# A change to a kernel

A Trainium2 kernel in raw Bass. Each change is traced through the code before it is run; then its result is given, and at the end why.

## The inputs

From the reference program:

~~~python
D_MODEL = 1024
BATCH = 1
SEQ = 512
DEPTH = 1
CHUNK = 64
Q_BLOCK = 128
N_HEADS = 8
HEAD_DIM = 64
ATTN_WIDTH = N_HEADS * 2 * HEAD_DIM
POOL_WINDOWS = (2, 4, 8, 16)
POOL_GROUP = 128
N_POOL_GROUPS = len(POOL_WINDOWS)
POOL_WIDTH = N_POOL_GROUPS * POOL_GROUP
IN_WIDTH = 3 * ATTN_WIDTH + POOL_WIDTH
N_BRANCHES = 2
N_BUCKETS = 32
MAX_DISTANCE = 128
MEM_LEN = 256
X_HEADS = 4
X_HEAD_DIM = D_MODEL // X_HEADS
N_EXPERTS = 32
TOP_K = 4
D_FF = D_MODEL
SWIGLU_ALPHA = 1.702
SWIGLU_LIMIT = 7.0
MOE_BLOCK = 128
EPS = 1e-6
kernel_name = "hybrid_diffattn_pool_moe_chunk_causal"
_drawn_inputs = setup_inputs
def setup_inputs(seed: int = 0) -> dict:
    key = jax.random.key(seed)
    ks = iter(jax.random.split(key, 40))
    L = DEPTH
    f32 = jnp.float32
    def nrm(shape, scale):
        return jax.random.normal(next(ks), shape, f32) * scale
    def gain(shape):
        return 1.0 + nrm(shape, 0.05)
    return {
        "x": nrm((BATCH, SEQ, D_MODEL), 1.0),
        "mem": nrm((BATCH, MEM_LEN, D_MODEL), 1.0),
        "norm_mix_g": gain((L, D_MODEL)),
        "w_in": nrm((L, D_MODEL, IN_WIDTH), D_MODEL ** -0.5),
        "lambda_q1": nrm((L, HEAD_DIM), 0.1),
        "lambda_k1": nrm((L, HEAD_DIM), 0.1),
        "lambda_q2": nrm((L, HEAD_DIM), 0.1),
        "lambda_k2": nrm((L, HEAD_DIM), 0.1),
        "rel_bias": nrm((N_BUCKETS, N_HEADS), 0.5),
        "subln_g": gain((L, 2 * HEAD_DIM)),
        "w_attn_up": nrm((L, ATTN_WIDTH, D_MODEL), ATTN_WIDTH ** -0.5),
        "pool_mix": nrm((L, N_POOL_GROUPS, POOL_GROUP, POOL_GROUP), POOL_GROUP ** -0.5),
        "pool_scale": 1.0 + nrm((L, POOL_WIDTH), 0.1),
        "w_pool_up": nrm((L, POOL_WIDTH, D_MODEL), POOL_WIDTH ** -0.5),
        "w_gate": nrm((L, D_MODEL, N_BRANCHES * D_MODEL), D_MODEL ** -0.5),
        "b_gate": nrm((L, N_BRANCHES * D_MODEL), 0.1),
        "w_out": nrm((L, D_MODEL, D_MODEL), D_MODEL ** -0.5),
        "norm_x_g": gain((L, D_MODEL)),
        "norm_mem_g": gain((L, D_MODEL)),
        "w_xq": nrm((L, D_MODEL, D_MODEL), D_MODEL ** -0.5),
        "w_xkv": nrm((L, D_MODEL, 2 * D_MODEL), D_MODEL ** -0.5),
        "w_xo": nrm((L, D_MODEL, D_MODEL), D_MODEL ** -0.5),
        "norm_ffn_g": gain((L, D_MODEL)),
        "w_router": nrm((L, D_MODEL, N_EXPERTS), D_MODEL ** -0.5),
        "b_router": nrm((L, N_EXPERTS), 0.01),
        "w_gu": nrm((L, N_EXPERTS, D_MODEL, 2 * D_FF), D_MODEL ** -0.5),
        "b_gu": nrm((L, N_EXPERTS, 2 * D_FF), 0.01),
        "w_down": nrm((L, N_EXPERTS, D_FF, D_MODEL), D_FF ** -0.5),
        "b_down": nrm((L, N_EXPERTS, D_MODEL), 0.01),
        "final_norm_g": gain((D_MODEL,)),
    }
def setup_inputs(seed=0):
    import zlib
    import numpy as np
    out = dict(_drawn_inputs(seed))
    spreads = {}
    factors = {'norm_x_g': 4.396, 'b_gu': 8.0, 'b_down': 8.0}
    for name, (base, spread) in spreads.items():
        noise = np.random.default_rng([zlib.crc32(name.encode()), seed]).standard_normal(out[name].shape)
        drawn = base * np.exp(spread * noise) if base else spread * noise
        out[name] = __import__('jax').numpy.asarray(drawn.astype(out[name].dtype))
    for name, factor in factors.items():
        out[name] = (out[name] * factor).astype(out[name].dtype)
    return out
~~~

## The kernel

This version passes the check below. Parts that the changes do not touch are left out, as marked.

~~~python
import math
from contextlib import ExitStack
import concourse.bass as bass
from concourse import mybir
from concourse.alu_op_type import AluOpType as ALU
F32 = mybir.dt.float32
F32R = mybir.dt.float32r
BF16 = mybir.dt.bfloat16
I32 = mybir.dt.int32
U32 = mybir.dt.uint32
ACT = mybir.ActivationFunctionType
AX = mybir.AxisListType
P = 128
D = 1024
KT = D // P
T = 512
TT = T // P
HEADS = 8
HD = 64
WINDOWS = (2, 4, 8, 16)
PAD = 16
CHUNK = 64
MEM = 256
XH = 4
E = 32
TOPK = 4
CAP = 96
EXTRA = T * TOPK // CAP
BLOCKS = E + EXTRA + 1
EPS = 1e-6
LAM_INIT = 0.8 - 0.6 * math.exp(0.0)
RELW = 640
NEG = -1e30
LIMIT = 7.0
ALPHA = 1.702
RING = 4
RAWS = 6
QTS = (0, 3, 1, 2)
UW = 2048
KB = 1024
SB0 = 16512
GROUPS = [("u", 1, 2, "dve"), ("q", 2, 2, "act"), ("k", 2, 2, "act"), ("v", 2, 2, "act"),
# ... lines 43 to 48 left out
    def __init__(self, name, c, index, first_unit, units, emptier, order):
        self.name, self.c, self.index = name, c, index
        self.first_unit, self.units = first_unit, units
        self.end_unit = first_unit + units
        self.emptier = emptier
        self.emptied = order + 1
        self.bank = 4 * (index % 2)
def plan_chunks():
    chunks, unit, emptied = [], 0, {"act": 0, "dve": 0}
    for name, n, units, emptier in GROUPS:
        for _ in range(n):
            c = sum(ch.name == name for ch in chunks)
            chunks.append(Chunk(name, c, len(chunks), unit, units, emptier, emptied[emptier]))
            unit += units
            emptied[emptier] += 1
    return chunks, unit
CHUNKS, DENSE_UNITS = plan_chunks()
assert DENSE_UNITS % RING == 0
OF = {name: [c for c in CHUNKS if c.name == name] for name, *_ in GROUPS}
VEC_ROWS = (("norm_mix_g", 8), ("norm_x_g", 8), ("norm_mem_g", 8), ("norm_ffn_g", 8), ("b_gate", 16),
            ("pool_scale", 4), ("subln_g", 1))
def bucket(rel):
    n = abs(rel)
    large = min(8 + sum(n * n >= 64 * 2 ** j for j in range(1, 9)), 15)
    return (16 if rel > 0 else 0) + (n if n < 8 else large)
def bucket_runs():
    runs = []
    for c in range(RELW):
        b = bucket(c - (T - 1))
        if runs and runs[-1][0] == b:
            runs[-1][2] = c + 1
        else:
            runs.append([b, c, c + 1])
    return runs
BUCKET_RUNS = bucket_runs()
def vec_column(name):
    at = 0
    for n, rows in VEC_ROWS:
        if n == name:
            return at
        at += rows
    raise KeyError(name)
def build(nc, A, out):
    with ExitStack() as ctx:
        def at(name, kb, shape, dt=F32):
            return nc.alloc_sbuf_tensor_at(name, shape, dt, offset=SB0 + int(kb * KB))
        small_at = [204 * KB]
        def small(name, shape, dt=F32):
            size = 4 if dt != BF16 else 2
            for n in shape[1:]:
                size *= n
            here = small_at[0]
            small_at[0] += (size + 31) // 32 * 32
            assert SB0 + small_at[0] <= 229344, name
            return nc.alloc_sbuf_tensor_at(name, shape, dt, offset=SB0 + here)
        def sem(name):
            return ctx.enter_context(nc.semaphore(name))
# ... lines 106 to 129 left out
        X = at("X", 160, [P, TT, D])
# ... lines 131 to 152 left out
        bias3 = at("bias3", 176, [96, 3 * D], BF16)
        btmp = at("btmp", 184, [96, 3 * D], BF16)
        junk_ffn = at("junk_ffn", 192, [P, D])
        gain_ffn = at("gain_ffn", 128, [P, D])
        gain_out = at("gain_out", 132, [P, D])
        xg = at("xg", 96, [CAP, D])
        xhi = at("xhi", 100, [P, KT, CAP], F32R)
        xlo = at("xlo", 104, [P, KT, CAP], F32R)
        glu = at("glu", 108, [CAP, D])
        sig = at("sig", 112, [CAP, D])
        lin = at("lin", 116, [CAP, D])
        hid = at("hid", 120, [CAP, D])
        ahi = at("ahi", 124, [P, KT, CAP], F32R)
        alo = at("alo", 136, [P, KT, CAP], F32R)
        ybuf = at("ybuf", 140, [CAP, D])
        added = at("added", 0, [P, TT, D])
        mark = at("mark", 183.0625, [1, 2])
# ... lines 170 to 185 left out
        def later(name, shape, dt=F32):
            size = 4 if dt != BF16 else 2
            for n in shape[1:]:
                size *= n
            here = late[0]
            late[0] += (size + 31) // 32 * 32
            return nc.alloc_sbuf_tensor_at(name, shape, dt, offset=SB0 + here)
        sel_gu = at("sel_gu", 182, [3 * E, CAP], BF16)
        sel_dn = at("sel_dn", 182.25, [3 * E, CAP], BF16)
        pick = at("pick", 182.5, [96, E], BF16)
        idx_cur = at("idx_cur", 182.75, [CAP, 1], I32)
        ycur = at("ycur", 183, [CAP, 2], I32)
# ... lines 198 to 200 left out
        ctl = at("ctl", 183.5, [1, EXTRA + 1], I32)
        entry = at("entry", 183.875, [P, TT * TOPK, 2], I32)
        tokf = at("tokf", 183.6875, [P, TT])
        first_idx = at("first_idx", 183.75, [CAP, 2], I32)
        logit = later("logit", [P, TT, E])
        top8 = later("top8", [P, TT, 8])
        topi = later("topi", [P, TT, 8], U32)
# ... lines 208 to 227 left out
        over_base = at("over_base", 148.5, [P, E])
        iota_j = at("iota_j", 148.75, [P, EXTRA])
        iota_s = at("iota_s", 150, [P, CAP])
        first_sel = at("first_sel", 140, [P, 2, TT, CAP])
        brt = at("brt", 149, [P, E])
        esum = at("esum", 149.25, [P, 2, TT])
        biasrep = at("biasrep", 152, [P, HEADS, RELW])
# ... lines 235 to 240 left out
        ps = ctx.enter_context(nc.psum_tensor("ps", [P, 8, 512], F32))
        hf_rows = nc.dram_tensor("hf_rows", [T + CAP, D], F32, kind="Internal").ap()
        slot_table = nc.dram_tensor("slot_table", [CAP * BLOCKS, 2], I32, kind="Internal").ap()
        moe_rows = nc.dram_tensor("moe_rows", [T + CAP, D], F32, kind="Internal").ap()
        bias_rows = nc.dram_tensor("bias_rows", [HEADS, P, RELW], F32, kind="Internal").ap()
        raw_landed = [sem(f"raw_landed{i}") for i in range(RAWS)]
        hi_done, lo_done, unit_used = sem("hi_done"), sem("lo_done"), sem("unit_used")
# ... lines 248 to 277 left out
        rlT_ps, rlT_ready = sem("rlT_ps"), sem("rlT_ready")
        first_sel_ready, first_ps, first_ready = sem("first_sel_ready"), sem("first_ps"), sem("first_ready")
        zeros_ready = sem("zeros_ready")
        idx_copied, gathered, x_turned, x_hi, x_ready = (
            sem(n) for n in ("idx_copied", "gathered", "x_turned", "x_hi", "x_ready"))
        sel_gu_ready, sel_dn_ready, gu_biased, dn_biased = (
            sem(n) for n in ("sel_gu_ready", "sel_dn_ready", "gu_biased", "dn_biased"))
        glu_ready, gu_read, sig_ready, t_ready, hid_ready, a_turned, a_hi, a_ready = (
            sem(n) for n in ("glu_ready", "gu_read", "sig_ready", "t_ready", "hid_ready", "a_turned",
# ... lines 287 to 292 left out
        NORM_X, NORM_MEM, NORM_HX, NORM_FFN, NORM_OUT = range(5)
        SQ_BEFORE = {NORM_X: 0, NORM_MEM: TT, NORM_HX: TT + 2, NORM_FFN: 2 * TT + 2}
        W = {"q": (A["w_in"][0], 0), "k": (A["w_in"][0], D), "v": (A["w_in"][0], 2 * D), "u": (A["w_in"][0], 3 * D),
# ... lines 296 to 298 left out
        UNITS = [(ch, h) for ch in CHUNKS for h in range(ch.units)]
        MAIN, TAIL = DENSE_UNITS - 4, DENSE_UNITS
        STEPS = HEADS * TT
        def landed(u):
            return 16 * (u // RING + 1)
        def moe_landed(m):
            dense_loads = DENSE_UNITS // RING if m % RAWS < RING else 0
            return 16 * (dense_loads + m // RAWS + 1)
# ... lines 307 to 311 left out
            def dense_unit(u):
                ch, half = UNITS[u]
                w, col = W[ch.name]
                if u >= RING:
                    sp.wait_ge(lo_done, u - RING + 1)
                src = w[half * 512:half * 512 + 512, col + ch.c * 512:col + ch.c * 512 + 512]
                dst = raw[:, u % RING, :].rearrange("p (k n) -> p k n", k=4)
                sp.dma_start(dst, src.rearrange("(k p) n -> p k n", p=P)).then_inc(raw_landed[u % RING], 16)
            for u in range(DENSE_UNITS):
                dense_unit(u)
            def gate_up_unit(e, k, m, lo_value=None):
                src = A["w_gu"][0][bass.ds(e, 1), k * P:(k + 1) * P, :].rearrange("a p n -> p (a n)")
                if lo_value is not None:
                    sp.wait_ge(lo_done, lo_value)
                sp.dma_start(raws[m % RAWS], src).then_inc(raw_landed[m % RAWS], 16)
            def down_unit(e, j, m, lo_value):
                src = A["w_down"][0][bass.ds(e, 1), 2 * j * P:(2 * j + 2) * P, :].rearrange(
                    "a (k p) n -> p (a k) n", p=P)
                sp.wait_ge(lo_done, lo_value)
                sp.dma_start(raws[m % RAWS].rearrange("p (k n) -> p k n", k=2), src
                             ).then_inc(raw_landed[m % RAWS], 16)
# ... lines 333 to 363 left out
        def _(pool):
# ... lines 365 to 424 left out
            g.iota(tokf[:, :], [[P, TT]], base=0, channel_multiplier=1,
                   allow_small_or_imprecise_dtypes=True).then_inc(late_const, 1)
            g.iota(iota_s[:, :], [[1, CAP]], base=0, channel_multiplier=0,
                   allow_small_or_imprecise_dtypes=True).then_inc(late_const, 1)
            g.memset(pick[:, :], 1.0).then_inc(const_step, 1)
            for n in range(3):
                pool.wait_ge(const_step, 4 + n)
# ... lines 432 to 435 left out
            pool.dma_start(slot_table.rearrange("(s b) a -> s (b a)", b=BLOCKS), empty[:, :, :].rearrange("s b a -> s (b a)")
                           ).then_inc(table_zeroed, 16)
            def gather(block_column, copied, turned_before):
                pool.wait_ge(table_in, 16)
                pool.wait_ge(x_turned, turned_before)
                g.tensor_copy(idx_cur[:, :], slots[:, bass.ds(block_column, 1), 0]).then_inc(idx_copied, 1)
                pool.wait_ge(rows_zeroed, 16 * (TT + 2))
                pool.wait_ge(hf_stored, 16 * TT)
                pool.wait_ge(idx_copied, copied)
                g.indirect_dma_start(out=xg[:, :], out_offset=None, in_=hf_rows,
                                     in_offset=bass.IndirectOffsetOnAxis(ap=idx_cur[:, :], axis=0)
                                     ).then_inc(gathered, 16)
            def select(sel, e, ready, biased=None, used=None):
                pool.wait_ge(const_step, 7)
                if used is not None:
                    pool.wait_ge(biased, used)
                g.tensor_copy(sel[:, :], pick[:, bass.ds(e, 1)].broadcast_to([3 * E, CAP])).then_inc(ready, 1)
            def add_rows(block_column, ready, before=None):
                if before is not None:
                    pool.wait_ge(y_added, before)
                g.tensor_copy(ycur[:, :], slots[:, bass.ds(block_column, 1), :].rearrange("s b a -> s (b a)")
                              ).then_inc(ycur_ready, 1)
                pool.wait_ge(rows_zeroed, 16 * (TT + 2))
                pool.wait_ge(y_copied, ready)
                pool.wait_ge(ycur_ready, ready)
                g.tensor_tensor(mark[:, 0:1], ident[0:1, 0:1], ident[0:1, 1:2], ALU.add)
                g.indirect_dma_start(out=moe_rows, out_offset=bass.IndirectOffsetOnAxis(ap=ycur[:, 0:1], axis=0),
                                     in_=ybuf[:, :], in_offset=None, compute_op=ALU.add).then_inc(y_added, 16)
            def gather_first(e):
                pool.wait_ge(first_ready, e + 1)
                g.indirect_dma_start(out=xg[:, :], out_offset=None, in_=hf_rows,
                                     in_offset=bass.IndirectOffsetOnAxis(ap=first_idx[:, e:e + 1], axis=0)
                                     ).then_inc(gathered, 16)
            select(sel_gu, 0, sel_gu_ready)
            select(sel_dn, 0, sel_dn_ready)
            pool.wait_ge(hf_stored, 16 * TT)
            gather_first(0)
            pool.wait_ge(x_turned, 1)
            gather_first(1)
            select(sel_gu, 1, sel_gu_ready, gu_biased, 1)
            pool.wait_ge(table_zeroed, 16)
            pool.wait_ge(dest_ready, 1)
            pool.wait_ge(gate_ready, 1)
            for n in range(TT * TOPK):
                g.indirect_dma_start(
                    out=slot_table, out_offset=bass.IndirectOffsetOnAxis(ap=dest[:, n:n + 1], axis=0),
                    in_=entry[:, n, :], in_offset=None).then_inc(table_filled, 16)
            pool.wait_ge(table_filled, 16 * TT * TOPK)
            pool.dma_start(slots[:, :, :].rearrange("s b a -> s (b a)"), slot_table.rearrange("(s b) a -> s (b a)", b=BLOCKS)
                           ).then_inc(table_in, 16)
            gather(2, 1, 2)
            select(sel_dn, 1, sel_dn_ready, dn_biased, 1)
            select(sel_gu, 2, sel_gu_ready, gu_biased, 2)
            gather(3, 2, 3)
# ... lines 490 to 511 left out
        def _(act):
            s = nc.scalar
            prepared = [0]
            def prep(u):
                act.wait_ge(raw_landed[u % RING], landed(u))
                if u >= RING:
                    act.wait_ge(unit_used, u - RING + 1)
                s.activation(whi[:, u % RING, :], raw[:, u % RING, :], ACT.Copy).then_inc(hi_done, 1)
            def prep_to(end):
                while prepared[0] < min(end, DENSE_UNITS + RING):
                    prep(prepared[0])
                    prepared[0] += 1
            def squares(which, tiles, src, junk):
                for t in tiles:
                    if t > 0:
                        act.wait_ge(sq_done, SQ_BEFORE[which] + t)
                    s.activation(junk, src(t), ACT.Square, accum_out=stat[:, which, t:t + 1]).then_inc(sq_done, 1)
            def turn_evac(turn, base, hi, gcol):
                for k in range(KT):
                    act.wait_ge(turned, KT * turn + k + 1)
                    s.activation(hi[:, k, :], ps[:, (base + k) % 8, :], ACT.Copy, scale=vecT[:, gcol + k:gcol + k + 1]
                                 ).then_inc(turn_hi, 1)
            def read_chunk(ch, tile, last=4, extra=None, held_back=0):
                act.wait_ge(unit_used, ch.end_unit)
                if extra:
                    act.wait_ge(*extra)
                for i in range(last):
                    ins = tile(i, ps[:, ch.bank + i, :])
                ins.then_inc(act_emptied, 1)
                prep_to(ch.end_unit + RING - held_back)
# ... lines 542 to 610 left out
            def gate1_evac(ch):
                read_chunk(ch, lambda i, b: s.activation(
                    gate1[:, 4 * ch.c + i, :], b, ACT.Sigmoid,
                    bias=vecT[:, bg + 8 + 4 * ch.c + i:bg + 8 + 4 * ch.c + i + 1]))
# ... lines 615 to 642 left out
            def cross_out(h):
                for j in range(2):
                    act.wait_ge(xo_ps, 2 * h + j + 1)
                    s.activation(oThi[:, 2 * h + j, :], ps[:, 4 + j, :], ACT.Copy).then_inc(xo_hi, 1)
# ... lines 647 to 669 left out
            for t in range(TT):
                act.wait_ge(hf_ready, t + 1)
                act.dma_start(hf_rows[t * P:(t + 1) * P, :], hf_tile[t]).then_inc(hf_stored, 16)
            for k in range(KT):
                act.wait_ge(hfT_ps, k + 1)
                s.activation(hfT[:, k, :], ps[:, (OF["xo"][0].bank + k) % 8, :], ACT.Copy).then_inc(hfT_ready, 1)
            act.wait_ge(rlT_ps, 1)
            s.activation(logitT[:, :], ps[0:E, OF["xo"][0].bank, :], ACT.Copy).then_inc(rlT_ready, 1)
            prep_to(DENSE_UNITS + RING)
            act.wait_ge(top_sub, 1)
            s.activation(gatew[:, :], gatew[:, :], ACT.Exp).then_inc(top_exp, 1)
            def hi(m, raw_value, used_value):
                act.wait_ge(raw_landed[m % RAWS], raw_value)
                act.wait_ge(unit_used, used_value)
                s.activation(whi[:, m % RING, :], raws[m % RAWS], ACT.Copy).then_inc(hi_done, 1)
            def gate(i1):
                act.wait_ge(glu_ready, i1)
                s.activation(sig[:, :], glu[:, :], ACT.Sigmoid, scale=ALPHA).then_inc(sig_ready, 1)
            def x_part(i1):
                act.wait_ge(x_turned, i1)
                s.activation(xhi[:, :, :], ps[:, 6:8, :].rearrange("p b (k n) -> p (b k) n", n=P)[:, :, 0:CAP], ACT.Copy
                             ).then_inc(x_hi, 1)
            def a_part(i1):
                act.wait_ge(a_turned, i1)
                s.activation(ahi[:, :, :], ps[:, 6:8, :].rearrange("p b (k n) -> p (b k) n", n=P)[:, :, 0:CAP], ACT.Copy
                             ).then_inc(a_hi, 1)
            def weigh(i1, used_value):
                act.wait_ge(ycur_ready, i1)
                act.wait_ge(unit_used, used_value)
                s.activation(ybuf[:, :], ps[0:CAP, 4:6, :].rearrange("p b n -> p (b n)"), ACT.Copy, scale=ycur[:, 1:2].bitcast(F32)
                             ).then_inc(y_copied, 1)
            U = DENSE_UNITS
            x_part(1)
            for j in range(4, 12):
                if j == 11:
                    gate(1)
                    x_part(2)
                hi(j, moe_landed(j), U + j - RING + 1)
            def block(i, last=False):
                for j in range(4, 12):
                    if j == 7:
                        a_part(i + 0)
                    hi(j + 8, 32 * i + (moe_landed(j + 8) - 32), 12 * i + (MAIN + j - RING + 1))
                gate(i + 1)
                x_part(i + 2)
                for j in range(12, 16):
                    if last and j == 13:
                        a_part(i + 1)
                    hi(j + 8, 32 * i + (moe_landed(j + 8) - 32), 12 * i + (MAIN + j - RING + 1))
                weigh(i + 0, 12 * i + (MAIN + 12))
# ... lines 720 to 742 left out
        def _(dve):
# ... lines 744 to 746 left out
            def link(ins):
                links[0] += 1
                ins.then_inc(chain, 1)
                dve.wait_ge(chain, links[0])
            def prep_to(end):
                while prepared[0] < min(end, DENSE_UNITS + RING):
                    u = prepared[0]
                    dve.wait_ge(hi_done, u + 1)
                    v_.tensor_tensor(wlo[:, u % RING, :], raw[:, u % RING, :], whi[:, u % RING, :].bitcast(F32),
                                     ALU.subtract).then_inc(lo_done, 1)
                    prepared[0] += 1
            def rstd(sums, width):
                n = sums.shape[-1]
                y, t = newton[:, 0, 0:n], newton[:, 1, 0:n]
                link(v_.tensor_scalar(sums, sums, 1.0 / width, EPS, ALU.mult, ALU.add))
                link(v_.tensor_scalar(y.bitcast(I32), sums.bitcast(I32), -0.5, float(0x5F3759DF), ALU.mult, ALU.add))
                for step in range(3):
                    link(v_.scalar_tensor_tensor(out=t, in0=y, scalar=-0.5, in1=y, op0=ALU.mult, op1=ALU.mult))
                    link(v_.tensor_tensor(t, t, sums, ALU.mult))
                    link(v_.scalar_tensor_tensor(out=sums if step == 2 else y, in0=t, scalar=1.5, in1=y, op0=ALU.add,
                                                 op1=ALU.mult))
            def norm(which, tiles, dst, src):
                dve.wait_ge(sq_done, SQ_BEFORE[which] + tiles[-1] + 1)
                rstd(stat[:, which, tiles[0]:tiles[-1] + 1], D)
                for t in tiles:
                    v_.tensor_scalar(dst(t), src(t), stat[:, which, t:t + 1], None, ALU.mult).then_inc(norm_ready, 1)
            def turn_evac(turn, base, hi, lo, gcol, ks=range(KT)):
                for k in ks:
                    dve.wait_ge(turn_hi, KT * turn + k + 1)
                    v_.scalar_tensor_tensor(out=lo[:, k, :], in0=ps[:, (base + k) % 8, :], scalar=vecT[:, gcol + k:gcol + k + 1],
                                            in1=hi[:, k, :].bitcast(F32), op0=ALU.mult, op1=ALU.subtract
                                            ).then_inc(turn_lo, 1)
# ... lines 779 to 913 left out
            def residual(half, ch, first_done, count):
                if half == 0:
                    dve.wait_ge(first_done, count)
                else:
                    dve.wait_ge(unit_used, ch.end_unit)
                for i in range(2):
                    x = X[:, 2 * half + i, :]
                    ins = v_.tensor_tensor(x, ps[:, ch.bank + 2 * i:ch.bank + 2 * i + 2, :].rearrange(
                        "p b n -> p (b n)"), x, ALU.add)
                ins.then_inc(dve_emptied, 1)
# ... lines 924 to 930 left out
            def cross_out(h):
                for j in range(2):
                    dve.wait_ge(xo_hi, 2 * h + j + 1)
                    v_.tensor_tensor(oTlo[:, 2 * h + j, :], ps[:, 4 + j, :], oThi[:, 2 * h + j, :].bitcast(F32),
                                     ALU.subtract).then_inc(xo_lo, 1)
# ... lines 936 to 956 left out
            link(v_.tensor_tensor(braw[:, :], braw[:, :], btmp[:, :], ALU.subtract))
            v_.tensor_copy(bias3[2 * E:3 * E, :], braw[2 * E:3 * E, :]).then_inc(bias3_ready, 1)
            dve.wait_ge(gains_in, 48)
            for half in range(2):
# ... lines 961 to 969 left out
            def lo(m, hi_value):
                dve.wait_ge(hi_done, hi_value)
                v_.tensor_tensor(wlo[:, m % RING, :], raws[m % RAWS], whi[:, m % RING, :].bitcast(F32),
                                 ALU.subtract).then_inc(lo_done, 1)
            def x_part(i1):
                dve.wait_ge(x_hi, i1)
                v_.tensor_tensor(xlo[:, :, :], ps[:, 6:8, :].rearrange("p b (k n) -> p (b k) n", n=P)[:, :, 0:CAP],
                                 xhi[:, :, :].bitcast(F32), ALU.subtract).then_inc(x_ready, 1)
            def a_part(i1):
                dve.wait_ge(a_hi, i1)
                v_.tensor_tensor(alo[:, :, :], ps[:, 6:8, :].rearrange("p b (k n) -> p (b k) n", n=P)[:, :, 0:CAP],
                                 ahi[:, :, :].bitcast(F32), ALU.subtract).then_inc(a_ready, 1)
            def gate(i1, used_value):
                dve.wait_ge(unit_used, used_value)
                v_.tensor_scalar(glu[:, :], ps[0:CAP, 0:2, :].rearrange("p b n -> p (b n)"), LIMIT, None, ALU.min
                                 ).then_inc(glu_ready, 1)
                v_.tensor_scalar(lin[:, :], ps[0:CAP, 2:4, :].rearrange("p b n -> p (b n)"), LIMIT, -LIMIT, ALU.min,
                                 ALU.max).then_inc(gu_read, 1)
                dve.wait_ge(glu_ready, i1)
                dve.wait_ge(gu_read, i1)
                v_.scalar_tensor_tensor(out=lin[:, :], in0=lin[:, :], scalar=1.0, in1=glu[:, :], op0=ALU.add,
                                        op1=ALU.mult).then_inc(t_ready, 1)
                dve.wait_ge(t_ready, i1)
                dve.wait_ge(sig_ready, i1)
                v_.tensor_tensor(hid[:, :], lin[:, :], sig[:, :], ALU.mult).then_inc(hid_ready, 1)
            dve.wait_ge(rl_ps, 1)
# ... lines 996 to 1004 left out
            v_.tensor_tensor(gw, top8[:, :, 0:TOPK], top8[:, :, 0:1].broadcast_to([P, TT, TOPK]),
                             ALU.subtract).then_inc(top_sub, 1)
            link(v_.tensor_copy(topif[:, :, :], topi[:, :, 0:TOPK]))
            dve.wait_ge(late_const, 7)
# ... lines 1009 to 1015 left out
            dve.wait_ge(rank_ps, 1)
            link(v_.tensor_copy(rank[:, :, :], ps[:, 1, 0:TT * E].rearrange("p (t e) -> p t e", t=TT)))
            dve.wait_ge(hf_stored, 16 * TT)
            for e in range(2):
                for t in range(TT):
                    v_.tensor_scalar(first_sel[:, e, t, :], iota_s[:, :], rank[:, t, e:e + 1], chosen[:, t, e:e + 1],
                                     ALU.is_equal, ALU.mult).then_inc(first_sel_ready, 1)
            for e in range(2):
                dve.wait_ge(first_ps, e + 1)
                v_.tensor_copy(first_idx[:, e:e + 1], ps[0:CAP, 3 + e, 0:1]).then_inc(first_ready, 1)
            dve.wait_ge(count_ps, 1)
            for i in range(2):
                v_.memset(extra[i][:, 0:16], 0.0)
            link(v_.tensor_copy(counts[:, :], ps[:, 5, 0:E]))
            own = base
            link(v_.tensor_scalar(own[:, :], counts[:, :], float(CAP), None, ALU.is_gt))
            for j in range(2, (T - 1) // CAP + 1):
                link(v_.scalar_tensor_tensor(out=own[:, :], in0=counts[:, :], scalar=float(j * CAP), in1=own[:, :],
# ... lines 1034 to 1067 left out
            v_.tensor_tensor(entry[:, :, 1].bitcast(F32).rearrange("p (t k) -> p t k", t=TT), gw,
                             esum[:, 1, :].unsqueeze(2).broadcast_to([P, TT, TOPK]), ALU.mult).then_inc(gate_ready, 1)
            link(v_.tensor_tensor(tail_le[:, :, :], upto[:, 16:].unsqueeze(1).broadcast_to([P, EXTRA, E]),
                                  iota_j[:, :].unsqueeze(2).broadcast_to([P, EXTRA, E]), ALU.is_le))
# ... lines 1072 to 1074 left out
            v_.tensor_copy(ctl[0:1, :], ctlf[0:1, :]).then_inc(ctl_ready, 1)
            U = DENSE_UNITS
            for j in range(4, 12):
                if j == 10:
                    gate(1, U + 8)
                    x_part(2)
                lo(j, U + j + 1)
            def block(i, last=False):
                for j in range(4, 12):
                    if j == 7:
                        a_part(i + 0)
                    lo(j + 8, 12 * i + (MAIN + j + 1))
                gate(i + 1, 12 * i + (MAIN + 8))
                x_part(i + 2)
                for j in range(12, 16):
                    if last and j == 13:
                        a_part(i + 1)
                    lo(j + 8, 12 * i + (MAIN + j + 1))
# ... lines 1093 to 1116 left out
        def _(pe):
            t_ = nc.tensor
            def split_product(dst, first, second, start, stop):
                t_.matmul(dst, first[0], second[0], start=start, stop=False)
                t_.matmul(dst, first[0], second[1], start=False, stop=False)
                return t_.matmul(dst, first[1], second[0], start=False, stop=stop)
            def free_banks(ch):
                if ch.index >= 2:
                    old = CHUNKS[ch.index - 2]
                    pe.wait_ge(act_emptied if old.emptier == "act" else dve_emptied, old.emptied)
# ... lines 1127 to 1169 left out
            def turn(base, src, ready, before, done, second=None):
                for pair in range(2):
                    for k0 in (0, KT // 2):
                        if pair == 0 and k0 and second is not None:
                            pe.wait_ge(*second)
                        for t in (2 * pair, 2 * pair + 1):
                            pe.wait_ge(ready, before + t + 1)
                            for k in range(k0, k0 + KT // 2):
                                tr = t_.transpose(ps[:, (base + k) % 8, t * P:(t + 1) * P],
                                                  src[t][:, k * P:(k + 1) * P], ident[:, :])
                                if t == TT - 1:
                                    tr.then_inc(done, 1)
# ... lines 1182 to 1201 left out
            def logits(st):
                h, qt = st // TT, QTS[st % TT]
                n = P * (qt + 1)
                if st >= 2:
                    pe.wait_ge(z_ready, 2 * (st - 1))
                for m in range(2):
                    mm = t_.matmul(ps[:, 2 * (st % 2) + m, 0:n], qa[m * HD:(m + 1) * HD, h, qt * P:(qt + 1) * P],
                                   kT[m * HD:(m + 1) * HD, h, 0:n], start=True, stop=True)
                mm.then_inc(logits_ps, 1)
# ... lines 1211 to 1270 left out
            def cross_logits(st):
                h, qt = st // TT, st % TT
                if st >= 2:
                    pe.wait_ge(xexp, st - 1)
                for j in range(2):
                    mm = t_.matmul(ps[:, st % 2, 0:MEM], qxT[:, 2 * h + j, qt * P:(qt + 1) * P], kxT[:, 2 * h + j, :],
                                   start=j == 0, stop=j == 1)
                mm.then_inc(xl_ps, 1)
# ... lines 1279 to 1308 left out
            ROUTER, TURNED = OF["xo"][0].bank, OF["xo"][0].bank + 1
            for k in range(KT):
                pe.wait_ge(hfT_ready, k + 1)
                mm = t_.matmul(ps[0:E, ROUTER, :], wr[:, k, :], hfT[:, k, :], start=k == 0, stop=k == KT - 1)
            mm.then_inc(rlT_ps, 1)
            pe.wait_ge(rlT_ready, 1)
            for t in range(TT):
# ... lines 1316 to 1320 left out
                    t_.matmul(ps[:, 1, t * E:(t + 1) * E], ones[:, :], chosenb[:, b, :], start=b == 0, stop=False)
                mm = t_.matmul(ps[:, 1, t * E:(t + 1) * E], lower[:, :], chosenb[:, t, :], start=t == 0, stop=True)
            mm.then_inc(rank_ps, 1)
            for e in range(2):
                for t in range(TT):
                    pe.wait_ge(first_sel_ready, TT * e + t + 1)
                    mm = t_.matmul(ps[0:CAP, 3 + e, 0:1], first_sel[:, e, t, :], tokf[:, t:t + 1], start=t == 0,
                                   stop=t == TT - 1)
                mm.then_inc(first_ps, 1)
            for t in range(TT):
                mm = t_.matmul(ps[:, 5, 0:E], ones[:, :], chosenb[:, t, :], start=t == 0, stop=t == TT - 1)
            mm.then_inc(count_ps, 1)
            def turn_x(i1, free=None):
                pe.wait_ge(gathered, 16 * i1)
                if free is not None:
                    pe.wait_ge(a_ready, free)
                for k in range(KT):
                    tr = t_.transpose(ps[:, 6 + k // 4, k % 4 * P:k % 4 * P + CAP], xg[:, k * P:(k + 1) * P],
                                      ident[0:CAP, 0:CAP])
                tr.then_inc(x_turned, 1)
            def turn_a(i1, free):
                pe.wait_ge(hid_ready, i1)
                pe.wait_ge(x_ready, free)
                for k in range(KT):
                    tr = t_.transpose(ps[:, 6 + k // 4, k % 4 * P:k % 4 * P + CAP], hid[:, k * P:(k + 1) * P],
                                      ident[0:CAP, 0:CAP])
                tr.then_inc(a_turned, 1)
            def gate_up(i1, first_lo, free=None, halfway=None):
                pe.wait_ge(sel_gu_ready, i1)
                if free is not None:
                    pe.wait_ge(gu_read, free)
                for n in range(4):
                    mm = t_.matmul(ps[0:CAP, n, :], sel_gu[:, :], bias3[:, n * 512:(n + 1) * 512], start=True, stop=False)
                mm.then_inc(gu_biased, 1)
                pe.wait_ge(x_ready, i1)
                for k in range(KT):
                    if k == KT // 2 and halfway is not None:
                        turn_a(*halfway)
                    slot = k % RING
                    pe.wait_ge(lo_done, first_lo + k)
                    for a, w in ((xhi, whi), (xhi, wlo), (xlo, whi)):
                        for n in range(4):
                            mm = t_.matmul(ps[0:CAP, n, :], a[:, k, :], w[:, slot, n * 512:(n + 1) * 512], start=False,
                                           stop=k == KT - 1 and a is xlo)
                    mm.then_inc(unit_used, 1)
            def down(i1, first_lo, free=None):
                pe.wait_ge(sel_dn_ready, i1)
                if free is not None:
                    pe.wait_ge(y_copied, free)
                for n in range(2):
                    mm = t_.matmul(ps[0:CAP, 4 + n, :], sel_dn[:, :], bias3[:, 2 * D + n * 512:2 * D + (n + 1) * 512],
                                   start=True, stop=False)
                mm.then_inc(dn_biased, 1)
                pe.wait_ge(a_ready, i1)
                for j in range(4):
                    pe.wait_ge(lo_done, first_lo + j)
                    for kk in range(2):
                        k = 2 * j + kk
                        for a, w in ((ahi, whi), (ahi, wlo), (alo, whi)):
                            for n in range(2):
                                c = kk * D + n * 512
                                mm = t_.matmul(ps[0:CAP, 4 + n, :], a[:, k, :], w[:, j, c:c + 512], start=False,
                                               stop=k == KT - 1 and a is alo)
                    mm.then_inc(unit_used, 1)
            U = DENSE_UNITS
            turn_x(1)
            gate_up(1, U + 1)
            turn_x(2)
            with pe.Fori(1, E) as i:
                gate_up(i + 1, 12 * i + (MAIN + 1), i + 0, (i + 0, i + 1))
                turn_x(i + 2, i + 0)
                down(i + 0, 12 * i + (MAIN + 9))
            turn_a(E, E + 1)
# ... lines 1394 to 1401 left out
INPUTS = ["x", "mem", "norm_mix_g", "w_in", "lambda_q1", "lambda_k1", "lambda_q2", "lambda_k2", "rel_bias",
# ... lines 1403 to 1405 left out
def shape_constants(np):
    means = np.array([[1.0 / min(t + 1, w) for w in WINDOWS for t in range(PAD)]], np.float32)
    return {"first_means": means}
def kernel(**inputs):
# ... lines 1410 to 1414 left out
    for name, a in list(((n, inputs[n]) for n in INPUTS)) + list(shape_constants(np).items()):
        a = np.ascontiguousarray(a)
        arrays[f"in_{name}"] = a
        handles[name] = nc.dram_tensor(f"in_{name}", a.shape, mybir.dt.from_np(a.dtype), kind="ExternalInput").ap()
    out = nc.dram_tensor("out", (1, T, D), F32, kind="ExternalOutput").ap()
# ... lines 1420 to 1423 left out
~~~

## The check

Each version is built for the chip and then run in the instruction-level simulator with its race detector on. The run must end, and the outputs must be finite and agree with the reference within bounds. A version can fail by a data race, a semaphore race, a deadlock, NaN or inf, wrong values, a read of memory that it has not written, or a refusal by the build. The simulator fills memory that was never written with NaN and refuses most reads of bytes that still belong to an earlier tile.

## Change 1, to the kernel above

~~~diff
--- before.py
+++ after.py
@@ -35,6 +35,7 @@
 ALPHA = 1.702
 RING = 4
 RAWS = 6
+FIRST = 3
 QTS = (0, 3, 1, 2)
 UW = 2048
 KB = 1024
@@ -156,14 +157,14 @@
         gain_ffn = at("gain_ffn", 128, [P, D])
         gain_out = at("gain_out", 132, [P, D])
         xg = at("xg", 96, [CAP, D])
-        xhi = at("xhi", 100, [P, KT, CAP], F32R)
-        xlo = at("xlo", 104, [P, KT, CAP], F32R)
+        xhi = at("xhi", 100, [P, KT, P], F32R)
+        xlo = at("xlo", 104, [P, KT, P], F32R)
         glu = at("glu", 108, [CAP, D])
         sig = at("sig", 112, [CAP, D])
         lin = at("lin", 116, [CAP, D])
         hid = at("hid", 120, [CAP, D])
-        ahi = at("ahi", 124, [P, KT, CAP], F32R)
-        alo = at("alo", 136, [P, KT, CAP], F32R)
+        ahi = at("ahi", 124, [P, KT, P], F32R)
+        alo = at("alo", 136, [P, KT, P], F32R)
         ybuf = at("ybuf", 140, [CAP, D])
         added = at("added", 0, [P, TT, D])
         mark = at("mark", 183.0625, [1, 2])
@@ -190,8 +191,8 @@
             here = late[0]
             late[0] += (size + 31) // 32 * 32
             return nc.alloc_sbuf_tensor_at(name, shape, dt, offset=SB0 + here)
-        sel_gu = at("sel_gu", 182, [3 * E, CAP], BF16)
-        sel_dn = at("sel_dn", 182.25, [3 * E, CAP], BF16)
+        sel_gu = at("sel_gu", 182, [3 * E, P], BF16)
+        sel_dn = at("sel_dn", 182.25, [3 * E, P], BF16)
         pick = at("pick", 182.5, [96, E], BF16)
         idx_cur = at("idx_cur", 182.75, [CAP, 1], I32)
         ycur = at("ycur", 183, [CAP, 2], I32)
@@ -201,7 +202,7 @@
         ctl = at("ctl", 183.5, [1, EXTRA + 1], I32)
         entry = at("entry", 183.875, [P, TT * TOPK, 2], I32)
         tokf = at("tokf", 183.6875, [P, TT])
-        first_idx = at("first_idx", 183.75, [CAP, 2], I32)
+        first_idx = at("first_idx", 183.75, [CAP, FIRST], I32)
         logit = later("logit", [P, TT, E])
         top8 = later("top8", [P, TT, 8])
         topi = later("topi", [P, TT, 8], U32)
@@ -228,7 +229,7 @@
         over_base = at("over_base", 148.5, [P, E])
         iota_j = at("iota_j", 148.75, [P, EXTRA])
         iota_s = at("iota_s", 150, [P, CAP])
-        first_sel = at("first_sel", 140, [P, 2, TT, CAP])
+        first_sel = at("first_sel", 116, [P, FIRST, TT, CAP])
         brt = at("brt", 149, [P, E])
         esum = at("esum", 149.25, [P, 2, TT])
         biasrep = at("biasrep", 152, [P, HEADS, RELW])
@@ -280,6 +281,7 @@
         zeros_ready = sem("zeros_ready")
         idx_copied, gathered, x_turned, x_hi, x_ready = (
             sem(n) for n in ("idx_copied", "gathered", "x_turned", "x_hi", "x_ready"))
+        pads_zeroed = sem("pads_zeroed")
         sel_gu_ready, sel_dn_ready, gu_biased, dn_biased = (
             sem(n) for n in ("sel_gu_ready", "sel_dn_ready", "gu_biased", "dn_biased"))
         glu_ready, gu_read, sig_ready, t_ready, hid_ready, a_turned, a_hi, a_ready = (
@@ -449,7 +451,7 @@
                 pool.wait_ge(const_step, 7)
                 if used is not None:
                     pool.wait_ge(biased, used)
-                g.tensor_copy(sel[:, :], pick[:, bass.ds(e, 1)].broadcast_to([3 * E, CAP])).then_inc(ready, 1)
+                g.tensor_copy(sel[:, 0:CAP], pick[:, bass.ds(e, 1)].broadcast_to([3 * E, CAP])).then_inc(ready, 1)
             def add_rows(block_column, ready, before=None):
                 if before is not None:
                     pool.wait_ge(y_added, before)
@@ -466,13 +468,24 @@
                 g.indirect_dma_start(out=xg[:, :], out_offset=None, in_=hf_rows,
                                      in_offset=bass.IndirectOffsetOnAxis(ap=first_idx[:, e:e + 1], axis=0)
                                      ).then_inc(gathered, 16)
+            g.memset(sel_gu[:, CAP:], 0.0).then_inc(pads_zeroed, 1)
+            g.memset(sel_dn[:, CAP:], 0.0).then_inc(pads_zeroed, 1)
             select(sel_gu, 0, sel_gu_ready)
             select(sel_dn, 0, sel_dn_ready)
             pool.wait_ge(hf_stored, 16 * TT)
+            pool.wait_ge(rlT_ps, 1)
+            for operand in (xhi, xlo, ahi, alo):
+                g.memset(operand[:, :, CAP:].bitcast(F32), 0.0).then_inc(pads_zeroed, 1)
             gather_first(0)
             pool.wait_ge(x_turned, 1)
             gather_first(1)
             select(sel_gu, 1, sel_gu_ready, gu_biased, 1)
+            pool.wait_ge(first_ready, 3)
+            g.tensor_copy(idx_cur[:, :], first_idx[:, 2:3]).then_inc(idx_copied, 1)
+            pool.wait_ge(x_turned, 2)
+            pool.wait_ge(idx_copied, 1)
+            g.indirect_dma_start(out=xg[:, :], out_offset=None, in_=hf_rows,
+                                 in_offset=bass.IndirectOffsetOnAxis(ap=idx_cur[:, :], axis=0)).then_inc(gathered, 16)
             pool.wait_ge(table_zeroed, 16)
             pool.wait_ge(dest_ready, 1)
             pool.wait_ge(gate_ready, 1)
@@ -483,7 +496,6 @@
             pool.wait_ge(table_filled, 16 * TT * TOPK)
             pool.dma_start(slots[:, :, :].rearrange("s b a -> s (b a)"), slot_table.rearrange("(s b) a -> s (b a)", b=BLOCKS)
                            ).then_inc(table_in, 16)
-            gather(2, 1, 2)
             select(sel_dn, 1, sel_dn_ready, dn_biased, 1)
             select(sel_gu, 2, sel_gu_ready, gu_biased, 2)
             gather(3, 2, 3)
@@ -687,11 +699,11 @@
                 s.activation(sig[:, :], glu[:, :], ACT.Sigmoid, scale=ALPHA).then_inc(sig_ready, 1)
             def x_part(i1):
                 act.wait_ge(x_turned, i1)
-                s.activation(xhi[:, :, :], ps[:, 6:8, :].rearrange("p b (k n) -> p (b k) n", n=P)[:, :, 0:CAP], ACT.Copy
+                s.activation(xhi[:, :, 0:CAP], ps[:, 6:8, :].rearrange("p b (k n) -> p (b k) n", n=P)[:, :, 0:CAP], ACT.Copy
                              ).then_inc(x_hi, 1)
             def a_part(i1):
                 act.wait_ge(a_turned, i1)
-                s.activation(ahi[:, :, :], ps[:, 6:8, :].rearrange("p b (k n) -> p (b k) n", n=P)[:, :, 0:CAP], ACT.Copy
+                s.activation(ahi[:, :, 0:CAP], ps[:, 6:8, :].rearrange("p b (k n) -> p (b k) n", n=P)[:, :, 0:CAP], ACT.Copy
                              ).then_inc(a_hi, 1)
             def weigh(i1, used_value):
                 act.wait_ge(ycur_ready, i1)
@@ -702,8 +714,9 @@
             x_part(1)
             for j in range(4, 12):
                 if j == 11:
+                    act.wait_ge(unit_used, U + 8)
+                    x_part(2)
                     gate(1)
-                    x_part(2)
                 hi(j, moe_landed(j), U + j - RING + 1)
             def block(i, last=False):
                 for j in range(4, 12):
@@ -973,18 +986,20 @@
                                  ALU.subtract).then_inc(lo_done, 1)
             def x_part(i1):
                 dve.wait_ge(x_hi, i1)
-                v_.tensor_tensor(xlo[:, :, :], ps[:, 6:8, :].rearrange("p b (k n) -> p (b k) n", n=P)[:, :, 0:CAP],
-                                 xhi[:, :, :].bitcast(F32), ALU.subtract).then_inc(x_ready, 1)
+                v_.tensor_tensor(xlo[:, :, 0:CAP], ps[:, 6:8, :].rearrange("p b (k n) -> p (b k) n", n=P)[:, :, 0:CAP],
+                                 xhi[:, :, 0:CAP].bitcast(F32), ALU.subtract).then_inc(x_ready, 1)
             def a_part(i1):
                 dve.wait_ge(a_hi, i1)
-                v_.tensor_tensor(alo[:, :, :], ps[:, 6:8, :].rearrange("p b (k n) -> p (b k) n", n=P)[:, :, 0:CAP],
-                                 ahi[:, :, :].bitcast(F32), ALU.subtract).then_inc(a_ready, 1)
-            def gate(i1, used_value):
+                v_.tensor_tensor(alo[:, :, 0:CAP], ps[:, 6:8, :].rearrange("p b (k n) -> p (b k) n", n=P)[:, :, 0:CAP],
+                                 ahi[:, :, 0:CAP].bitcast(F32), ALU.subtract).then_inc(a_ready, 1)
+            def gate(i1, used_value, between=None):
                 dve.wait_ge(unit_used, used_value)
                 v_.tensor_scalar(glu[:, :], ps[0:CAP, 0:2, :].rearrange("p b n -> p (b n)"), LIMIT, None, ALU.min
                                  ).then_inc(glu_ready, 1)
                 v_.tensor_scalar(lin[:, :], ps[0:CAP, 2:4, :].rearrange("p b n -> p (b n)"), LIMIT, -LIMIT, ALU.min,
                                  ALU.max).then_inc(gu_read, 1)
+                if between is not None:
+                    between()
                 dve.wait_ge(glu_ready, i1)
                 dve.wait_ge(gu_read, i1)
                 v_.scalar_tensor_tensor(out=lin[:, :], in0=lin[:, :], scalar=1.0, in1=glu[:, :], op0=ALU.add,
@@ -1016,17 +1031,20 @@
             dve.wait_ge(rank_ps, 1)
             link(v_.tensor_copy(rank[:, :, :], ps[:, 1, 0:TT * E].rearrange("p (t e) -> p t e", t=TT)))
             dve.wait_ge(hf_stored, 16 * TT)
-            for e in range(2):
+            for e in range(FIRST):
                 for t in range(TT):
                     v_.tensor_scalar(first_sel[:, e, t, :], iota_s[:, :], rank[:, t, e:e + 1], chosen[:, t, e:e + 1],
                                      ALU.is_equal, ALU.mult).then_inc(first_sel_ready, 1)
-            for e in range(2):
+            def first_index(e, bank):
                 dve.wait_ge(first_ps, e + 1)
-                v_.tensor_copy(first_idx[:, e:e + 1], ps[0:CAP, 3 + e, 0:1]).then_inc(first_ready, 1)
+                v_.tensor_copy(first_idx[:, e:e + 1], ps[0:CAP, bank, 0:1]).then_inc(first_ready, 1)
+            first_index(0, 3)
+            first_index(1, 4)
             dve.wait_ge(count_ps, 1)
             for i in range(2):
                 v_.memset(extra[i][:, 0:16], 0.0)
             link(v_.tensor_copy(counts[:, :], ps[:, 5, 0:E]))
+            first_index(2, 4)
             own = base
             link(v_.tensor_scalar(own[:, :], counts[:, :], float(CAP), None, ALU.is_gt))
             for j in range(2, (T - 1) // CAP + 1):
@@ -1076,8 +1094,7 @@
             U = DENSE_UNITS
             for j in range(4, 12):
                 if j == 10:
-                    gate(1, U + 8)
-                    x_part(2)
+                    gate(1, U + 8, between=lambda: x_part(2))
                 lo(j, U + j + 1)
             def block(i, last=False):
                 for j in range(4, 12):
@@ -1321,15 +1338,19 @@
                     t_.matmul(ps[:, 1, t * E:(t + 1) * E], ones[:, :], chosenb[:, b, :], start=b == 0, stop=False)
                 mm = t_.matmul(ps[:, 1, t * E:(t + 1) * E], lower[:, :], chosenb[:, t, :], start=t == 0, stop=True)
             mm.then_inc(rank_ps, 1)
-            for e in range(2):
+            def first_slots(e, bank):
                 for t in range(TT):
                     pe.wait_ge(first_sel_ready, TT * e + t + 1)
-                    mm = t_.matmul(ps[0:CAP, 3 + e, 0:1], first_sel[:, e, t, :], tokf[:, t:t + 1], start=t == 0,
+                    mm = t_.matmul(ps[0:CAP, bank, 0:1], first_sel[:, e, t, :], tokf[:, t:t + 1], start=t == 0,
                                    stop=t == TT - 1)
                 mm.then_inc(first_ps, 1)
+            first_slots(0, 3)
+            first_slots(1, 4)
             for t in range(TT):
                 mm = t_.matmul(ps[:, 5, 0:E], ones[:, :], chosenb[:, t, :], start=t == 0, stop=t == TT - 1)
             mm.then_inc(count_ps, 1)
+            pe.wait_ge(first_ready, 2)
+            first_slots(2, 4)
             def turn_x(i1, free=None):
                 pe.wait_ge(gathered, 16 * i1)
                 if free is not None:
@@ -1350,17 +1371,17 @@
                 if free is not None:
                     pe.wait_ge(gu_read, free)
                 for n in range(4):
-                    mm = t_.matmul(ps[0:CAP, n, :], sel_gu[:, :], bias3[:, n * 512:(n + 1) * 512], start=True, stop=False)
+                    mm = t_.matmul(ps[:, n, :], sel_gu[:, :], bias3[:, n * 512:(n + 1) * 512], start=True, stop=False)
                 mm.then_inc(gu_biased, 1)
                 pe.wait_ge(x_ready, i1)
                 for k in range(KT):
                     if k == KT // 2 and halfway is not None:
-                        turn_a(*halfway)
+                        halfway()
                     slot = k % RING
                     pe.wait_ge(lo_done, first_lo + k)
                     for a, w in ((xhi, whi), (xhi, wlo), (xlo, whi)):
                         for n in range(4):
-                            mm = t_.matmul(ps[0:CAP, n, :], a[:, k, :], w[:, slot, n * 512:(n + 1) * 512], start=False,
+                            mm = t_.matmul(ps[:, n, :], a[:, k, :], w[:, slot, n * 512:(n + 1) * 512], start=False,
                                            stop=k == KT - 1 and a is xlo)
                     mm.then_inc(unit_used, 1)
             def down(i1, first_lo, free=None):
@@ -1368,7 +1389,7 @@
                 if free is not None:
                     pe.wait_ge(y_copied, free)
                 for n in range(2):
-                    mm = t_.matmul(ps[0:CAP, 4 + n, :], sel_dn[:, :], bias3[:, 2 * D + n * 512:2 * D + (n + 1) * 512],
+                    mm = t_.matmul(ps[:, 4 + n, :], sel_dn[:, :], bias3[:, 2 * D + n * 512:2 * D + (n + 1) * 512],
                                    start=True, stop=False)
                 mm.then_inc(dn_biased, 1)
                 pe.wait_ge(a_ready, i1)
@@ -1379,15 +1400,15 @@
                         for a, w in ((ahi, whi), (ahi, wlo), (alo, whi)):
                             for n in range(2):
                                 c = kk * D + n * 512
-                                mm = t_.matmul(ps[0:CAP, 4 + n, :], a[:, k, :], w[:, j, c:c + 512], start=False,
+                                mm = t_.matmul(ps[:, 4 + n, :], a[:, k, :], w[:, j, c:c + 512], start=False,
                                                stop=k == KT - 1 and a is alo)
                     mm.then_inc(unit_used, 1)
             U = DENSE_UNITS
             turn_x(1)
-            gate_up(1, U + 1)
-            turn_x(2)
+            pe.wait_ge(pads_zeroed, 6)
+            gate_up(1, U + 1, halfway=lambda: turn_x(2))
             with pe.Fori(1, E) as i:
-                gate_up(i + 1, 12 * i + (MAIN + 1), i + 0, (i + 0, i + 1))
+                gate_up(i + 1, 12 * i + (MAIN + 1), i + 0, lambda: turn_a(i + 0, i + 1))
                 turn_x(i + 2, i + 0)
                 down(i + 0, 12 * i + (MAIN + 9))
             turn_a(E, E + 1)
~~~

### Trace

1. The diff, in order.
 - `FIRST = 3` is added.
 - `xhi`, `xlo`, `ahi`, `alo` get 128 columns instead of 96. `sel_gu` and `sel_dn` get 128. `first_idx` gets 3 columns.
 - `first_sel` moves from 140 to 116 with 3 experts.
 - Semaphore `pads_zeroed` is new.
 - Pool: `select` writes `0:CAP`. Six pad memsets are added, with a `rlT_ps` wait. The third gather comes from `first_idx[:, 2:3]` through `idx_cur`, and `gather(2, 1, 2)` goes.
 - ACT: the parts write `0:CAP`. `x_part(2)` waits `unit_used >= U + 8` and precedes `gate(1)`.
 - DVE: the parts write `0:CAP`, `gate` takes `between`, three `first_sel` sets are made, and `first_index(2, 4)` follows the counts.
 - PE: `first_slots(2, 4)`, outputs on all 128 partitions in banks 0-5, `halfway` as a callable, `turn_x(2)` inside `gate_up(1)`.

2. Sizes. `xhi` is 8*128*4 = 4096 bytes, 100 to 104 KB, and `xlo` ends at 108, where `glu` starts. `ahi` ends at 128, where `gain_ffn` starts. `alo` ends at 140, where `ybuf` starts. `sel_gu` is 256 bytes, 182 to 182.25. `sel_dn` ends at 182.5, where `pick` starts. `first_idx` is 12 bytes at 183.75, below `entry` at 183.875. Among the printed tensors these meet end to end. Lines 170 to 185 and 106 to 129 are left out, so tenants there cannot be listed.

3. `first_sel` is 3*4*96*4 = 4608 bytes, 116 to 120.5. That covers `lin` and the first 512 bytes of `hid`. Could `gate(1)` overwrite it before PE reads it? DVE writes `lin` only after `first_index(2, 4)` has waited `first_ps >= 3`, and that increment sits on the last matmul that reads expert 2. The lifetimes are ordered. For the earlier tenant, DVE has waited `rank_ps` and `hf_stored >= 64` before the first write. So PE has finished the router matmuls and the row stores are complete.

4. `first_sel_ready` counts 4, 8, 12. PE waits 4*e + t + 1, whose last value is 12. PE uses bank 3 for expert 0, bank 4 for 1, bank 5 for counts, then bank 4 again. Does the reuse collide with the DVE read of expert 1? `pe.wait_ge(first_ready, 2)` comes first, and the second increment rides on DVE's copy out of bank 4. DVE reaches `first_index(2, 4)` after the counts copy and waits for 3. PE needs only `first_ready` 2 and `count_ps` already issued, so there is no cycle. Bank 5 is read by DVE while PE writes bank 4, which are different banks.

5. Bank 4 is next written by `down(1)`, after `turn_a(1)` waited `hid_ready >= 1`, which DVE raises after `first_index(2)`. That also covers bank 5. `gate_up(1)` writes bank 1 on all partitions, where DVE read `rank` from all 128. `turn_x(1)` waits `gathered >= 16`, whose gather waited `first_ready >= 1`, raised after the linked rank copy. Bank 3 is covered by the same increment.

6. Pads. What supplies rows 96 to 127? The stationary columns 96:128 of `sel_gu`, `xhi`, `xlo`, `ahi`, `alo`, `sel_dn` are all memset, each with +1, six in total. PE waits `pads_zeroed >= 6` before `gate_up(1)`. Only Pool increments it, and 6 is the full count, so no partial count can satisfy the wait. Later writers (`select`, `x_part`, `a_part`) touch `0:CAP` only, so the pads stay zero and disjoint. Rows 96 to 127 of the output get zero sums that no printed line reads.

7. Operand legality. The memset is on SBUF, in F32 through `bitcast`, and all bits zero is exact in F32R. Stationary 128 columns, moving 512, one bank per output: legal. The bias matmul contracts 96 partitions into 128 outputs. Its `start=True` now clears and sets the fourth quadrant in the same instruction, so the following `start=False` matmuls accumulate there on defined data. That fits the PSUM page of the Trainium skill, where the bits go by quadrant and column. Whether the builder wants an F32R producer for F32R operands is not something the Trainium skill says.

8. Do the pad memsets land on live data? Pool waits `hf_stored >= 64` and `rlT_ps >= 1` before those of `xhi`, `xlo`, `ahi` and `alo`. Thus `hf_tile` has been read by the stores, and `hfT` by the router. DVE work on the norms precedes `hf_ready`. Whether some late scratch lies at 103 to 104, 107 to 108, 127 to 128 or 139 to 140 KB rests on left-out lines. Deadlock: `rlT_ps` needs no Pool work issued after these lines in what is printed.

9. Third gather. Pool waits `first_ready >= 3`, copies column 2, and raises `idx_copied` to 1. It waits `x_turned >= 2` so that `xg` is free, and waits for the copy. `gathered` reaches 48 only after both earlier gathers were consumed, so increments cannot mix. `gather(3, 2, 3)` then waits `x_turned >= 3`, meaning the third gather has landed and `idx_cur` is free. It expects `idx_copied` 2, and two copies were made. Counts agree.

10. Removed waits: `table_in`, `rows_zeroed`, `hf_stored` for block 2. `hf_stored` was waited above. Indices are tokens 0 to 511, or 0 for an empty slot, so the zero rows are not needed; experts 0 and 1 already work so. `gather(3, ...)` still waits `table_in` and `rows_zeroed` before any `add_rows` in the order printed. Could ACT's `weigh(1)` have leaned on the old wait? It waits `ycur_ready >= 1`, which comes from `add_rows`, itself waiting `rows_zeroed`.

11. `turn_x(2)` at k = 4 of `gate_up(1)`: banks 6 and 7 must be free of block 1. PE waited `x_ready >= 1` before k = 0, and that increment follows ACT's read too. `xhi` is still in use for k = 4..7. ACT waits `unit_used >= U + 8`, and DVE's `gate` waits the same before `between`. Neither overwrites early.

12. Progress. PE k = 4 needs `gathered >= 32`: Pool issues it after `x_turned` 1, with no later dependency. Pool's third gather needs `x_turned` 2, which needs k = 0..3, that is `lo_done` U + 4, from `prep_to(DENSE_UNITS + RING)` units, and `x_ready` 1. DVE's `x_part(1)` call is in left-out lines; nothing printed for DVE waits on `table_in`. DVE at j = 10 has done lo up to U + 10, while PE needs U + 8. ACT's `hi(10)` needs U + 7. ACT at j = 11 then does `x_part(2)`, DVE's `between` sees `x_hi` 2, and ACT's `gate(1)` sees `glu_ready` 1, already raised. DVE waits `sig_ready` last. With the old ACT order (`gate` first) this would also work; no cycle arises in the new one.

13. Loop trips. At i = 1, `gate_up(2)` waits `gu_read` 1 and `x_ready` 2; the lambda calls `turn_a(1, 2)` inside the trip, so `i` is bound correctly. `turn_x(3)` waits `gathered` 48 and `a_ready` 1. `down(1)` raises `dn_biased` 1, releasing `select(sel_dn, 1)`. Pool then waits `gu_biased` 2, already met. A middle trip i = 16 has `turn_a(16, 17)`. The last, i = 31, has `gate_up(32)` and `turn_x(33)`, as before. Calls in lines 1394 to 1401 are left out; a tuple passed there would fail, but none is visible.

14. Weighing. All printed counts, banks and lifetimes close. The riskiest new accesses are `first_sel` at 116 and the early pad memsets of `xhi`, `xlo`, `ahi` and `alo`, closed by `dve.wait_ge(hf_stored, 16 * TT)` with `rank_ps`, and by `pool.wait_ge(hf_stored, 16 * TT)` with `pool.wait_ge(rlT_ps, 1)`. What remains is unseen scratch placement and an unseen caller. The forecast is a pass.

Verdict before the run: it passes the check (chance of passing: 77 in 100).

### Result

The version passed the check. It also gave the right result on a Trainium2 chip.

## Why change 1 passed

A near version failed with a data race:

~~~text
RaceCondition: Single-core race (core 0)
WRITE(xhi_104) without proper synchronization with prior op READ(xhi_104) which is PE instruction #2775, but this WRITE is only synchronized with PE instructions through #2767.
Prior Instruction I-6703 :  PE Matmult out=[dt.float32@ps_set+1536:[[4096, 128], [1, 512]]] in=[dt.float32r@wlo_53_set+1536:[[8192, 128], [1, 512]], dt.float32r@xhi_104_set+512:[[1024, 128], [1, 128]]] start_tensor_calc=False stop_tensor_calc=False tile_size=(128, 128) tile_position=(0, 0) 
[cut]
~~~

From that version to this one:

~~~diff
--- before.py
+++ after.py
@@ -714,7 +714,7 @@
             x_part(1)
             for j in range(4, 12):
-                if j == 8:
+                if j == 11:
+                    act.wait_ge(unit_used, U + 8)
                     x_part(2)
-                if j == 11:
                     gate(1)
                 hi(j, moe_landed(j), U + j - RING + 1)
@@ -993,5 +993,5 @@
                 v_.tensor_tensor(alo[:, :, 0:CAP], ps[:, 6:8, :].rearrange("p b (k n) -> p (b k) n", n=P)[:, :, 0:CAP],
                                  ahi[:, :, 0:CAP].bitcast(F32), ALU.subtract).then_inc(a_ready, 1)
-            def gate(i1, used_value):
+            def gate(i1, used_value, between=None):
                 dve.wait_ge(unit_used, used_value)
                 v_.tensor_scalar(glu[:, :], ps[0:CAP, 0:2, :].rearrange("p b n -> p (b n)"), LIMIT, None, ALU.min
@@ -999,4 +999,6 @@
                 v_.tensor_scalar(lin[:, :], ps[0:CAP, 2:4, :].rearrange("p b n -> p (b n)"), LIMIT, -LIMIT, ALU.min,
                                  ALU.max).then_inc(gu_read, 1)
+                if between is not None:
+                    between()
                 dve.wait_ge(glu_ready, i1)
                 dve.wait_ge(gu_read, i1)
@@ -1092,8 +1094,6 @@
             U = DENSE_UNITS
             for j in range(4, 12):
-                if j == 8:
-                    x_part(2)
                 if j == 10:
-                    gate(1, U + 8)
+                    gate(1, U + 8, between=lambda: x_part(2))
                 lo(j, U + j + 1)
             def block(i, last=False):
~~~

The easiest break is the second block's overwrite of `xhi`. `turn_x(2)` now runs at k = 4 of `gate_up(1)`, so `x_turned` reaches 2 while PE still has to read `xhi` for k = 4 to 7.

The near version let ACT run `x_part(2)` at `j == 8`, guarded only by `x_turned`. Its message fits. `xhi_104_set+512` is k = 4 and `wlo_53_set+1536` is slot 0, n = 3. That is the eighth matmul after the transposes, so #2767 is likely the last transpose and #2775 this read.

This version adds `act.wait_ge(unit_used, U + 8)`, and the last matmul of k = 7 supplies that increment. Reaching `j == 11` alone would leave k = 7 open, since `hi(10)` waits only for `U + 7`.

On DVE, `gate(1, U + 8, between=lambda: x_part(2))` waits for the same count before `xlo` is written. The near version likely raced there too; its message names only `xhi`.

Before the change, `turn_x(2)` followed the whole of `gate_up(1)`, so `x_turned` 2 covered all the reads.

The deciding rule is in the code and the message: a semaphore orders only PE work up to the instruction that raises it. The simulator and the chip both passed this version.

The trace in hindsight. The forecast was right, and step 11 decided it: both writers wait for `U + 8` while k = 4..7 is still to be read. Step 14 ranked `first_sel` and the pad memsets as riskiest and left this overwrite out.

Step 10 is false where it says `ycur_ready` "comes from `add_rows`, itself waiting `rows_zeroed`". The copy that raises `ycur_ready` is issued before that wait, so it does not imply it. Earlier `gather(3, 2, 3)` carries the `table_in` and `rows_zeroed` waits.

Step 8 also misplaces the pad memsets when it looks only at the last KB of each operand. `operand[:, :, CAP:]` is the last 128 bytes of each of the eight 512-byte rows, so the writes are spread over all of 100 to 108, 124 to 128 and 136 to 140 KB.

Steps 2, 8, 12 and 13 rested partly on left-out lines: scratch placement, DVE's `x_part(1)` and further callers. Step 7 left the F32R producer rule open. The pass settles these for the check, and the chip run gave the right result.

To carry over. When a transpose for the next block is moved into the middle of a matmul loop, check that whoever overwrites the stationary operand waits for the loop's last matmul, since the transpose's own semaphore covers only the work before it.
